# A change to a kernel

A Trainium2 kernel in raw Bass for eight cores. Each change is traced through the code before it is run; then its result is given, and at the end why.

## The inputs

From the reference program:

~~~python
D_MODEL = 2048
BATCH = 1
SEQ = 512
DEPTH = 1
CHUNK = 64
Q_BLOCK = 128
HEAD_DIM = 128
N_HEADS_TOTAL = D_MODEL // HEAD_DIM
N_MEM_HEADS = 4
N_FOX_HEADS = (N_HEADS_TOTAL - N_MEM_HEADS) // 2
N_GDN_HEADS = N_HEADS_TOTAL - N_MEM_HEADS - N_FOX_HEADS
FOX_W = N_FOX_HEADS * HEAD_DIM
GDN_W = N_GDN_HEADS * HEAD_DIM
MEM_W = N_MEM_HEADS * HEAD_DIM
MIX_W = FOX_W + GDN_W + MEM_W
MEM_LEN = 256
CONV_WIDTH = 4
FF_DIM = -(-8 * D_MODEL // (3 * 256)) * 256
NORM_EPS = 1e-6
_SIZES = (FOX_W, FOX_W, FOX_W, N_FOX_HEADS,
          3 * GDN_W, GDN_W, N_GDN_HEADS, N_GDN_HEADS,
          MEM_W)
IN_COLS = sum(_SIZES)
SPLITS = tuple(int(s) for s in np.cumsum(_SIZES)[:-1])
kernel_name = "hymba_fox_gdn_memory_layer"
_drawn_inputs = setup_inputs
def setup_inputs(seed: int = 0) -> dict:
    key = jax.random.key(seed)
    ks = jax.random.split(key, 24)
    nrm = lambda k, shape, s: jax.random.normal(k, shape, jnp.float32) * s
    gain = lambda k, shape: 1.0 + 0.02 * jax.random.normal(k, shape, jnp.float32)
    dt = jnp.exp(jax.random.uniform(ks[9], (DEPTH, N_GDN_HEADS), jnp.float32,
                                    minval=math.log(1e-3), maxval=math.log(1e-1)))
    return {
        "x": nrm(ks[0], (BATCH, SEQ, D_MODEL), 1.0),
        "mem": nrm(ks[1], (BATCH, MEM_LEN, D_MODEL), 1.0),
        "norm_mix": gain(ks[2], (DEPTH, D_MODEL)),
        "w_in": nrm(ks[3], (DEPTH, D_MODEL, IN_COLS), D_MODEL ** -0.5),
        "fox_f_bias": 2.0 + 0.1 * jax.random.normal(ks[4], (DEPTH, N_FOX_HEADS), jnp.float32),
        "fox_q_norm": gain(ks[5], (DEPTH, HEAD_DIM)),
        "fox_k_norm": gain(ks[6], (DEPTH, HEAD_DIM)),
        "gdn_conv": nrm(ks[7], (DEPTH, CONV_WIDTH, 3 * GDN_W), CONV_WIDTH ** -0.5),
        "gdn_a_log": jnp.log(jax.random.uniform(ks[8], (DEPTH, N_GDN_HEADS), jnp.float32, minval=1.0, maxval=16.0)),
        "gdn_dt_bias": dt + jnp.log(-jnp.expm1(-dt)),
        "gdn_out_norm": gain(ks[10], (DEPTH, HEAD_DIM)),
        "mem_norm": gain(ks[11], (DEPTH, D_MODEL)),
        "w_mem_kv": nrm(ks[12], (DEPTH, D_MODEL, 2 * MEM_W), D_MODEL ** -0.5),
        "mem_q_norm": gain(ks[13], (DEPTH, HEAD_DIM)),
        "mem_k_norm": gain(ks[14], (DEPTH, HEAD_DIM)),
        "w_out": nrm(ks[15], (DEPTH, MIX_W, D_MODEL), MIX_W ** -0.5),
        "norm_ffn": gain(ks[16], (DEPTH, D_MODEL)),
        "w_gate_up": nrm(ks[17], (DEPTH, D_MODEL, 2 * FF_DIM), D_MODEL ** -0.5),
        "w_down": nrm(ks[18], (DEPTH, FF_DIM, D_MODEL), FF_DIM ** -0.5),
    }
def setup_inputs(seed=0):
    import zlib
    import numpy as np
    out = dict(_drawn_inputs(seed))
    spreads = {}
    factors = {'norm_mix': 3.78,
     'fox_f_bias': 109.816,
     'fox_q_norm': 8.0,
     'fox_k_norm': 8.0,
     'gdn_out_norm': 6.664,
     'mem_norm': 8.0,
     'mem_q_norm': 8.0,
     'mem_k_norm': 8.0,
     'norm_ffn': 11.683}
    for name, (base, spread) in spreads.items():
        noise = np.random.default_rng([zlib.crc32(name.encode()), seed]).standard_normal(out[name].shape)
        drawn = base * np.exp(spread * noise) if base else spread * noise
        out[name] = __import__('jax').numpy.asarray(drawn.astype(out[name].dtype))
    for name, factor in factors.items():
        out[name] = (out[name] * factor).astype(out[name].dtype)
    return out
~~~

## The kernel

This version passes the check below. Parts that the changes do not touch are left out, as marked.

~~~python
from contextlib import ExitStack
from dataclasses import dataclass
import numpy as np
import concourse.bass as bass
from concourse import mybir
F32 = mybir.dt.float32
F32R = mybir.dt.float32r
ALU = mybir.AluOpType
ACT = mybir.ActivationFunctionType
AX = mybir.AxisListType
P = 128
N_CORES = 8
D_MODEL = 2048
SEQ = 512
OWN = SEQ // N_CORES
# ... lines 16 to 18 left out
CHUNK = 64
# ... lines 20 to 30 left out
NCH = SEQ // CHUNK
assert OWN == CHUNK
ROW_G = N_FOX
N_PAIRS = N_GDN // 2
# ... lines 35 to 40 left out
NG = N_FOX + 2 * N_GDN
# ... lines 42 to 53 left out
SLOT = 1024
SCRATCH = 256
UPG = KD // 2
VPG = 2 * UPG
OUT_UNIT0 = N_GROUPS * UPG
# ... lines 59 to 65 stand in the diff
    if v == N_OUT_VISITS - 1:
        return range(early, N_OUT)
    at = lambda i: 2 * i if i <= PREP_UNITS else min(early, 2 * PREP_UNITS + (i - PREP_UNITS) // 2)
    return range(at(v), at(v + 1))
FFN_UNIT0 = OUT_UNIT0 + N_OUT
N_CHUNKS = FF // 512
N_CG = D_MODEL // 512
RAW = 4
RAW_BIG = 8
SPL = 3
# ... lines 76 to 89 left out
GU_END = [max(i for i, p in enumerate(FFN) if p[0] == "gu" and p[1] == c) for c in range(N_CHUNKS)]
# ... lines 91 to 97 left out
N_PROJ = sum(b[0] < OUT_UNIT0 for b in BLOCKS)
EARLY_PLACES = ["extra0", "extra1", "own0", "own1", "ring1", "spare", "own2"]
# ... lines 100 to 113 left out
BLOCK_OF = {u: i for i, b in enumerate(BLOCKS) for u in b}
CONST = {}
def const_array():
    t = np.arange(P)
    r, c = t[:, None] % CHUNK, np.arange(CHUNK)[None, :]
# ... lines 119 to 130 left out
    at = 0
# ... lines 132 to 144 left out
PAR = {}
# ... lines 146 to 152 left out
def build(nc, x, mem, w_proj, w_out, w_gate_up, w_down, const, gate_mats, par, mask, keep, carry, gate_rows, out):
    ctx = ExitStack()
    with ctx:
        at = [1024 + SCRATCH]
        def place(name, cols, dt=F32, offset=None):
            if offset is None:
                offset = at[0]
                at[0] += -(-4 * cols // 32) * 32
            return nc.alloc_sbuf_tensor_at(name, [P, cols], dt, offset=offset)
        x_at = at[0]
# ... lines 163 to 168 left out
        split_at = at[0]
# ... lines 170 to 172 left out
        assert at[0] - split_at == 4 * 3 * 2 * SLOT
        m_at = at[0]
# ... lines 175 to 187 left out
        res_at = at[0] - 4 * TT * D_MODEL
# ... lines 189 to 200 left out
        qs, q2, q_sq2, orn = (pair_of(part_of(2 * OWN)) for _ in range(4))
        a_sb, dqk = (part_of(OWN) for _ in range(2))
        o_sq = qs.rearrange("p a t -> p (a t)")
        work = place("work", 6 * SLOT)
# ... lines 205 to 212 stand in the diff
        lt = work[:, 5632:6144].rearrange("p (c j) -> p c j", c=NCH)
        cin_k, cin_v = res_t[:, 0:SEQ + HALO], res_t[:, SEQ + HALO:2 * (SEQ + HALO)]
        @dataclass
        class HeadTiles:
# ... lines 217 to 231 left out
        early_tiles = HeadTiles(cols_of(work, 2048, SEQ), cols_of(work, 2560, SEQ), cols_of(work, 4096, OWN + SEQ),
                                cols_of(work, 4672, OWN), cols_of(work, 3072, OWN + SEQ), cols_of(work, 5120, SEQ),
                                cols_of(work, 3648, TT * OWN), cols_of(work, 0, SEQ))
# ... lines 235 to 239 left out
        h_gain = work[:, 0:1024].rearrange("p (k t) -> p k t", k=KD)
        gu_tok, silu_gate = work[:, 1024:1536], work[:, 1536:1792].rearrange("p (f t) -> p f t", f=4)
        h_sq = [work[:, 1792 + 512 * i:2304 + 512 * i] for i in range(2)]
        fold = work[:, 2816:2944]
        keep_t = work[0:NG, 5120:5632]
        rows, carry_t = work[0:NG, 1024:1536], work[0:NG, 1536:2048]
        gate_m = work[:, 3072:4096].rearrange("p (i c) -> p i c", i=8)
        mem_in = work[:, 1024:1024 + MT * D_MODEL].rearrange("p (t c) -> p t c", t=MT)
# ... lines 248 to 251 left out
        gz = work[0:NG, 0:SEQ]
        gl = work[0:NG, SEQ:2 * SEQ]
        nc_row_t = place("nc_row", SEQ)
        nc_row = nc_row_t[0:OWN]
        gb_row = place("gb_row", SEQ)[:, :].rearrange("p (c j) -> p c j", c=NCH)
# ... lines 257 to 260 left out
        K = {n: cst[:, a:b] for n, (a, b) in CONST.items()}
# ... lines 262 to 265 left out
        A = {n: prm[:, a:b] for n, (a, b) in PAR.items()}
        gate_w = A["gate_w"].rearrange("p (k c) -> p k c", k=KD)
        conv_w = A["conv"].rearrange("p (s h j) -> p s h j", s=3, h=N_GDN)
# ... lines 269 to 275 left out
        coef = small(1)
# ... lines 277 to 282 left out
        kdf = small(nc8).rearrange("p (h c) -> p h c", h=N_PAIRS)
# ... lines 284 to 298 left out
        q_root = small(1 + N_MEM)
        comb = small(2)
        assert at[0] <= 224 * 1024, at[0]
        psum = ctx.enter_context(nc.psum_tensor("psum", [P, 8 * 512], F32))
# ... lines 303 to 309 stand in the diff
        two = lambda t, i: t[:, 2 * SLOT * i:2 * SLOT * i + 2 * SLOT]
        places = {f"big{i}": two(big_raw, i // 2 + RAW_BIG // 2 * (i % 2)) for i in range(RAW_BIG)}
        places |= {"spare": two(res_t, 3), "own2": two(own_raw, 0)}
        for i in range(2):
# ... lines 314 to 317 left out
        def sem(name):
            if name not in sems:
                sems[name] = ctx.enter_context(nc.semaphore(name))
            return sems[name]
# ... lines 322 to 350 left out
        def head_visit(t):
            out_ = []
            for n, (kind, h) in enumerate(GROUPS):
# ... lines 354 to 356 left out
                if 0 <= v < (GDN_VISITS if kind == "gdn" else 16):
                    out_.append((n, kind, h, v))
            return out_
# ... lines 360 to 368 stand in the diff
            return 10 if n < N_GROUPS - 1 else 9
        def turn_visit(n):
            return 13 if n < N_GROUPS - 1 else 11
# ... lines 372 to 382 left out
        def own_ready_for(eng, what, h):
            eng.wait_ge(sem("own_ready"), 1 + max(i for i, (w, h0) in enumerate(OWN_COLS) if w == what and h0 <= h))
        def bcl(ap, n):
            return ap.unsqueeze(2).to_broadcast([ap.shape[0], ap.shape[1], n])
        block = ctx.enter_context(nc.Block())
        @block.sync
        def _(sp):
# ... lines 390 to 415 left out
            first, early = N_PROJ + len(EARLY_PLACES), N_PROJ - 8
            for b in [*range(early), *range(N_PROJ, first), *range(early, N_PROJ), *range(first, len(BLOCKS))]:
# ... lines 418 to 426 left out
        def _(pe):
            mm = nc.tensor.matmul
# ... lines 429 to 486 left out
            def own_mms(u, g, k, a):
                hi, lo = w_tiles(u, a, a + OWN_W)
                dst = bank[0][:, 0:OWN_W]
                if OWN_COLS[g][0] == "gq":
                    ts_ = slice(SEQ - P, SEQ)
                    mm(dst, x_hi[:, k, ts_], hi, start=(k == 0), stop=False)
                    mm(dst, x_hi[:, k, ts_], lo, start=False, stop=False)
                    return mm(dst, x_lo[:, k, ts_], hi, start=False, stop=(k == KD - 1))
# ... lines 495 to 497 left out
            def own_turn(i):
                pe.wait_ge(sem("own_copied"), i + 1)
                pe.wait_ge(sem("const_in"), 16)
                for j in range(2):
                    if OWN_COLS[i][0] == "gq":
                        dst, fold = bank[0][:, j * P:j * P + OWN + HALO], K["ident"][:, P - OWN - HALO:P]
                    else:
                        dst, fold = bank[0][:, j * OWN:j * OWN + OWN], K["ident64"]
                    last = mm(dst, own_tok[:, j * HD:j * HD + HD], fold, start=True, stop=True)
# ... lines 507 to 536 left out
                last.then_inc(unit_done, 1)
            def banks_free(n):
                if n == 0:
                    pe.wait_ge(sem("gate_exps"), 1)
# ... lines 541 to 548 stand in the diff
                tl = tiles_of(n)
                pe.wait_ge(sem("sq_ready"), refined(n) + 1)
                if kind == "fox":
                    mm(T[0][:, OWN0:SEQ], K["ones"], tl.q_sq, start=True, stop=True)
                else:
                    mm(T[0][0:OWN, 0:1], tl.q_sq, K["ones"][:, 0:1], start=True, stop=True)
                nk = MEM_LEN if kind == "mem" else SEQ
                mm(T[1][:, 0:nk], ones_r[:, :], k_sq_hi[:, 0:nk], start=True, stop=False)
                mm(T[1][:, 0:nk], ones_r[:, :], k_sq_lo[:, 0:nk], start=False, stop=True) \
                    .then_inc(sem("ssq_ready"), 1)
            def mem_side(n, h, v):
# ... lines 560 to 563 left out
                if v == 7:
                    for t in range(MT):
                        last = nc.tensor.transpose(T[2][:, t * P:t * P + P], tl.v_all[:, t * P:t * P + P], K["ident"])
                    last.then_inc(sem("tok_ready"), 1)
                if v == 8:
# ... lines 569 to 571 left out
                    mm(T[0][0:OWN, 0:MEM_LEN], mq[:, h, :], tl.k_all[:, 0:MEM_LEN], start=True, stop=True) \
                        .then_inc(sem("mem_scores"), 1)
                if v == turn_visit(n):
                    pe.wait_ge(sem("mem_probs"), h + 1)
                    for i in range(MT):
                        last = nc.tensor.transpose(T[1][:, i * OWN:i * OWN + OWN], tl.pr[:, i * P:i * P + P],
                                                   K["ident"][0:OWN, 0:OWN])
                    last.then_inc(sem("mem_turned_p"), 1)
                if v == turn_visit(n) + 1:
                    pe.wait_ge(sem("mem_pt"), h + 1)
                    pe.wait_ge(sem("vtok_ready"), refined(n) + 1)
                    for i in range(MT):
                        last = mm(T[2][:, 0:OWN], tl.vtok[:, i, :], tl.pt[:, i * OWN:i * OWN + OWN], start=(i == 0),
                                  stop=(i == MT - 1))
                    last.then_inc(sem("mem_pv"), 1)
            def fox_side(n, h, v):
# ... lines 588 to 591 left out
                if v == 7:
                    for t in range(TT):
                        last = nc.tensor.transpose(T[2][:, t * P:t * P + P], tl.v_all[:, t * P:t * P + P], K["ident"])
                    last.then_inc(sem("tok_ready"), 1)
                if v == 8:
                    pe.wait_ge(sem("qn_ready"), refined(n) + 1)
                    pe.wait_ge(sem("kn_ready"), refined(n) + 1)
                    mm(T[0][0:OWN, :], tl.qn, tl.k_all, start=True, stop=True).then_inc(sem("fox_scores"), 1)
# ... lines 600 to 605 left out
                if v == turn_visit(n) + 1:
                    pe.wait_ge(sem("fox_pt"), h + 1)
                    pe.wait_ge(sem("vtok_ready"), refined(n) + 1)
                    for i in range(TT):
                        last = mm(T[2][:, 0:OWN], tl.vtok[:, i, :], tl.pt[:, i * OWN:i * OWN + OWN], start=(i == 0),
                                  stop=(i == TT - 1))
                    last.then_inc(sem("fox_pv"), 1)
            def gdn_side(n, h, v):
# ... lines 614 to 616 left out
                rows = [slice(64 * a, 64 * a + 64) for a in range(2)]
                if v == 3:
# ... lines 619 to 621 left out
                    for c in range(NCH):
                        for a in range(2):
                            last = mm(T[2][rows[a], 64 * c:64 * c + 64], k2[:, c, a], k2[:, c, a], start=True, stop=True)
                    last.then_inc(sem("gram_ready"), 1)
                    for c in range(NCH):
                        nc.tensor.transpose(T[c // 4][:, c % 4 * P:c % 4 * P + P],
                                                   k2[:, c].rearrange("p a t -> p (a t)"), K["ident"])
                if v == 5:
# ... lines 630 to 632 left out
                    for c in range(NCH):
                        last = nc.tensor.transpose(bank[3 + 4 * (c // 4)][:, c % 4 * P:c % 4 * P + P],
                                                   v2[:, c].rearrange("p a t -> p (a t)"), K["ident"])
                    last.then_inc(sem("v_turned"), 1)
                l, second = level(v)
                if 1 <= l <= 5 and not second:
# ... lines 639 to 641 left out
                    else:
                        pe.wait_ge(sem("inv_updated"), 5 * p + l - 1)
                    for c in range(NCH):
                        for s in rows:
                            last = mm(y_ps[s, 64 * c:64 * c + 64], coup[s, (l - 1) % 2, c], inv[s, 0, c], start=True, stop=True)
                    last.then_inc(sem("y_ready"), 1)
                    if l == 1:
                        pe.wait_ge(sem("v_scaled"), p + 1)
                        for a in range(2):
                            last = mm(at_ps[rows[a], :], k2[:, NCH - 1, a], q2[:, a], start=True, stop=True)
                        last.then_inc(sem("at_ready"), 1)
                if 1 <= l <= 5 and second:
                    pe.wait_ge(sem("y_copied"), 5 * p + l)
                    if l == 1:
                        pe.wait_ge(sem("at_scaled"), p + 1)
                    for c in range(NCH):
                        for s in rows:
# ... lines 659 to 679 stand in the diff
                    pe.wait_ge(sem("b_copied"), NCH * p + NCH - c)
                    if c == NCH - 1:
                        pe.wait_ge(sem("k_scaled"), p + 1)
                    if c > 0:
                        for a, s in enumerate(rows):
                            last = mm(q_ps[a], kbg[s, c], b_sb[s, c], start=True, stop=True)
                        last.then_inc(sem("q_ready"), 1)
                    else:
                        for i in range(NCH):
# ... lines 689 to 695 stand in the diff
            def out_unit(j):
                u, (i, hf) = OUT_UNIT0 + j, OUT[j]
                kind, h = MIX[i]
                pe.wait_ge(sem(kind + "_mixed"), h // 2 + 1 if kind == "gdn" else h + 1)
# ... lines 700 to 733 left out
            for hf in range(2):
                pe.wait_ge(sem("h_added"), hf + 1)
                for b in range(4):
                    last = nc.tensor.transpose(bank[4 + hf][:, P * b:P * b + P], resid[hf][:, P * b:P * b + P], K["ident"])
                last.then_inc(sem("h_turned"), 1)
            def h_sum():
                pe.wait_ge(sem("part_sq"), 2)
                pe.wait_ge(sem("fold_made"), 1)
                mm(bank[7][:, 0:1], fold, ss2[:, 0:1], start=True, stop=False)
                mm(bank[7][:, 0:1], fold, ss2[:, 1:2], start=False, stop=True).then_inc(sem("ss2_sum"), 1)
# ... lines 744 to 768 left out
        def _(act):
# ... lines 770 to 775 left out
            def hi_half(u):
# ... lines 777 to 783 left out
                fn(w_hi[:, s:s + unit_cols(u)], raw_unit(u), ACT.Copy).then_inc(hi_done, 1)
# ... lines 785 to 807 left out
            def x_split(k):
                act.wait_ge(sem("x_turned"), k + 1)
                fn(x_hi[:, k, :], x_bank(k), ACT.Copy, scale=A["norm_mix"][:, k:k + 1]).then_inc(sem("x_hi_done"), 1)
            def mem_split(j):
                act.wait_ge(sem("mem_turned"), j + 1)
                for k in (2 * j, 2 * j + 1):
                    fn(um_hi[:, k, :], mem_bank(j)[:, (k % 2) * 256:(k % 2) * 256 + 256], ACT.Copy,
                       scale=A["mem_norm"][:, k:k + 1]).then_inc(sem("mem_hi_done"), 1)
            def take_k(n, kind, h):
# ... lines 817 to 820 left out
                fn(dst, bank[1][:, 0:w], ACT.Copy).then_inc(sem("bank1_taken"), 1)
            def own_copy(g):
# ... lines 823 to 825 left out
                fn(own_tok, bank[0][:, 0:OWN_W], ACT.Copy).then_inc(sem("own_copied"), 1)
            def own_take(i):
# ... lines 828 to 836 left out
                fn(dst, src, ACT.Silu if what == "z" else ACT.Copy).then_inc(sem("own_ready"), 1)
                if what == "z":
                    roots_table()
            def squares(n, kind, h):
# ... lines 841 to 851 left out
                fn(k_sq_hi[:, 0:nk], tl.k_sq[:, 0:nk], ACT.Copy).then_inc(sem("sq_hi_done"), 1)
            def factors(n, kind):
# ... lines 854 to 860 left out
                inv_root(q_root[0:OWN, n:n + 1], T[0][0:OWN, 0:1], 1.0 / HD).then_inc(sem("rn_ready"), 1)
            def mem_side(n, h, v):
# ... lines 863 to 867 left out
                if v == exp_visit(n):
                    act.wait_ge(sem("mem_max"), h + 1)
                    fn(tl.pr[:, 0:MEM_LEN], T[0][0:OWN, 0:MEM_LEN], ACT.Exp, scale=q_root[0:OWN, n:n + 1], bias=nmx,
                       accum_out=rsum).then_inc(sem("mem_exp"), 1)
                if v == turn_visit(n):
                    act.wait_ge(sem("mem_turned_p"), h + 1)
                    fn(tl.pt[:, 0:MT * OWN], T[1][:, 0:MT * OWN], ACT.Copy).then_inc(sem("mem_pt"), 1)
            def fox_side(n, h, v):
# ... lines 876 to 886 left out
                if v == exp_visit(n):
                    act.wait_ge(sem("fox_max"), h + 1)
                    fn(tl.pr, tl.pr, ACT.Exp, bias=nmx, accum_out=rsum).then_inc(sem("fox_exp"), 1)
                if v == turn_visit(n):
                    act.wait_ge(sem("fox_turned_p"), h + 1)
                    fn(tl.pt, T[1][:, 0:TT * OWN], ACT.Copy).then_inc(sem("fox_pt"), 1)
            def gdn_side(n, h, v):
                p, a = divmod(h, 2)
                if v == 0 and a == 0:
# ... lines 896 to 899 left out
                    for i in range(2):
                        act.dma_start(gb_row[64 * i:64 * i + 64].rearrange("p c j -> p (c j)"),
# ... lines 902 to 904 left out
                if v == 2:
                    act.wait_ge(sem("conv_step"), 3 * TAPS * h + 2 * TAPS)
                    fn(q2[:, a], q2[:, a], ACT.Silu)
                    fn(k2[:, :, a], k2[:, :, a], ACT.Silu).then_inc(sem("k_silu"), 1)
# ... lines 909 to 914 left out
                if v == 5:
                    act.wait_ge(sem("ss_ready"), p + 1)
                    fn(k_ln, k_ss, ACT.Ln, bias=eps).then_inc(sem("k_ln"), 1)
                    act.wait_ge(sem("f_args"), p + 1)
                    fn(f_exp, f_arg, ACT.Exp)
# ... lines 920 to 926 stand in the diff
                    act.wait_ge(sem("k_silu"), h + 1)
                    fn(q_sq2, q2, ACT.Square, scale=HD * EPS ** 0.5)
                l, second = level(v)
# ... lines 930 to 955 stand in the diff
                fn(gl, gl, ACT.Ln, bias=K["ones"][0:NG, 0:1]).then_inc(sem("gate_ln"), 1)
            def gate_factors():
                act.wait_ge(sem("gate_sums"), 1)
                act.dma_start(mask_t, mask).then_inc(sem("mask_in"), 16)
                act.wait_ge(sem("gate_sums_read"), 1)
                fn(egl, bank[5][:, 6 * n4:8 * n4].rearrange("p (j t h) -> p j t h", j=2, t=TT), ACT.Exp)
                fn(kdf, g_suffix, ACT.Exp).then_inc(sem("gate_exps"), 1)
            for k in range(4):
                x_split(k)
            for t in range(OUT_VISIT0 + N_OUT_VISITS):
# ... lines 966 to 975 left out
                if t == 4:
                    act.wait_ge(sem("wg_clear"), 1)
                    fn(wg[:, :, 0:NG], gate_w, ACT.Copy).then_inc(sem("gate_w_hi"), 1)
# ... lines 979 to 986 left out
                if t == VPG:
                    act.wait_ge(sem("gates_ready"), 1)
                    fn(gz, bank[3][WG_LO:WG_LO + NG, :], ACT.Copy).then_inc(sem("gates_low"), 1)
# ... lines 990 to 995 left out
                if t == VPG + 3:
                    act.wait_ge(sem("rows_summed"), 1)
                    act.dma_start(gate_rows[0:NG, :], rows).then_inc(sem("rows_stored"), 16)
# ... lines 999 to 1019 left out
            for c in range(N_CHUNKS):
# ... lines 1021 to 1023 left out
                fn(gu_tok, bank[c % 2], ACT.Copy, scale=r2).then_inc(sem("gu_copied"), 1)
# ... lines 1025 to 1030 left out
        def _(dve):
            tt, ts, stt, copy = (nc.vector.tensor_tensor, nc.vector.tensor_scalar, nc.vector.scalar_tensor_tensor,
# ... lines 1033 to 1038 left out
            def lo_half(u):
# ... lines 1040 to 1043 left out
                tt(w_lo[:, s], raw_unit(u), w_hi[:, s].bitcast(F32), ALU.subtract).then_inc(lo_done, 1)
# ... lines 1045 to 1054 left out
            def take_v(n, kind, h):
# ... lines 1056 to 1063 left out
                copy(dst, bank[2][:, 0:w]).then_inc(sem("bank2_taken"), 1)
# ... lines 1065 to 1079 left out
            def scale_probs(kind, n, h, w):
# ... lines 1081 to 1083 left out
                ts(pr[:, 0:w], pr[:, 0:w], rrec, None, ALU.mult).then_inc(sem(kind + "_probs"), 1)
            def mem_side(n, h, v):
# ... lines 1086 to 1090 left out
                if v == 7:
                    dve.wait_ge(sem("tok_ready"), refined(n) + 1)
                    copy(tl.vtok[:, 0:MT, :].rearrange("p t d -> p (t d)"), T[2][:, 0:MEM_LEN]).then_inc(sem("vtok_ready"), 1)
                if v == 9:
                    dve.wait_ge(sem("mem_scores"), h + 1)
                    link(nc.vector.tensor_reduce(mx, T[0][0:OWN, 0:MEM_LEN], AX.X, ALU.max))
                    stt(nmx, mx, -1.0, q_root[0:OWN, n:n + 1], ALU.mult, ALU.mult).then_inc(sem("mem_max"), 1)
                if v == exp_visit(n) + 1:
                    scale_probs("mem", n, h, MEM_LEN)
                if v == turn_visit(n) + 1:
                    dve.wait_ge(sem("mem_pv"), h + 1)
                    copy(mix[:, MIX.index(("mem", h)), :], T[2][:, 0:OWN]).then_inc(sem("mem_mixed"), 1)
            def fox_side(n, h, v):
                tl = tiles_of(n)
                if v == NORM + 1:
                    refine_roots(n, "fox")
                    stt(tl.qn, fq[:, h, :], comb[:, 1:2], tl.q_sq, ALU.mult, ALU.mult).then_inc(sem("qn_ready"), 1)
                if v == 6:
                    dve.wait_ge(sem("nc_row_in"), 16 * (h + 1))
                    dve.wait_ge(sem("mask_in"), 16)
                    tt(tl.ncb, mask_t, nc_row, ALU.subtract).then_inc(sem("ncb_ready"), 1)
                if v == 7:
                    dve.wait_ge(sem("tok_ready"), refined(n) + 1)
                    copy(tl.vtok.rearrange("p t d -> p (t d)"), T[2]).then_inc(sem("vtok_ready"), 1)
                if v == 8:
                    dve.wait_ge(sem("ncb_ready"), h + 1)
                    dve.wait_ge(sem("fox_scores"), h + 1)
                    link(nc.vector.tensor_tensor_reduce(tl.pr, T[0][0:OWN, :], tl.ncb, 1.0, -3e38, ALU.add, ALU.max, mx))
                    ts(nmx, mx, -1.0, None, ALU.mult).then_inc(sem("fox_max"), 1)
                if v == exp_visit(n) + 1:
                    scale_probs("fox", n, h, SEQ)
                if v == turn_visit(n) + 1:
                    dve.wait_ge(sem("fox_pv"), h + 1)
                    copy(mix[:, MIX.index(("fox", h)), :], T[2][:, 0:OWN]).then_inc(sem("fox_mixed"), 1)
            def inv_turn():
                flat = [inv[:, w].rearrange("p c j -> p (c j)") for w in range(2)]
                return nc.vector.transpose(flat[0], flat[1])
            def conv(n, h, v):
# ... lines 1129 to 1138 left out
                for step in range(4 * v, 4 * v + 4) if v < 2 else range(2 * v + 4, 2 * v + 6):
                    j, s = order[step]
                    w = conv_w[:, s, h, j:j + 1]
                    src, dst = ((gq[:, h, j:j + OWN], q2[:, a]), (by_chunk(cin_k[:, j:j + SEQ]), k2[:, :, a]),
                                (by_chunk(cin_v[:, j:j + SEQ]), v2[:, :, a]))[s]
                    if j == 0:
                        ins = ts(dst, src, w, None, ALU.mult)
                    else:
                        dve.wait_ge(sem("conv_step"), 3 * TAPS * h + order.index((j - 1, s)) + 1)
                        ins = stt(dst, src, w, dst, ALU.mult, ALU.add)
                    ins.then_inc(sem("conv_step"), 1)
            def gdn_side(n, h, v):
# ... lines 1151 to 1155 left out
                wide = lambda ap: ap.unsqueeze(1).to_broadcast([P, NCH, CHUNK])
                gram = T[2].rearrange("p (c j) -> p c j", c=NCH)
                if v == 4:
                    dve.wait_ge(sem("gram_ready"), p + 1)
                    link(tt(lt, gram, wide(K["ident64"]), ALU.mult))
                    nc.vector.tensor_reduce(k_ss, lt, AX.X, ALU.add).then_inc(sem("ss_ready"), 1)
                if v == 5:
                    dve.wait_ge(sem("k_ln"), p + 1)
                    if p == 0:
                        dve.wait_ge(sem("gate_exps"), 1)
# ... lines 1166 to 1172 stand in the diff
                    tt(lt, gram, dec, ALU.mult).then_inc(sem("lt_ready"), 1)
                    dve.wait_ge(sem("lt_ready"), p + 1)
                    link(tt(inv[:, 1], lt, wide(K["pair0"]), ALU.mult))
                    link(tt(inv[:, 1], wide(K["ident64"]), inv[:, 1], ALU.subtract))
                    inv_turn().then_inc(sem("inv0_turned"), 1)
                    dve.wait_ge(sem("v_turned"), p + 1)
                    for i in (1, 0):
                        cs = slice(4 * i, 4 * i + 4)
                        last = tt(vb[:, cs], bank[3 + 4 * i].rearrange("p (c d) -> p c d", c=4), bcl(f_exp[:, 1, cs], HD), ALU.mult)
                    last.then_inc(sem("v_scaled"), 1)
                    for i in range(2):
                        cs = slice(4 * i, 4 * i + 4)
                        last = tt(kbg[:, cs], T[i].rearrange("p (c d) -> p c d", c=4), bcl(f_exp[:, 0, cs], HD), ALU.mult)
                    last.then_inc(sem("k_scaled"), 1)
                if v == 7:
                    dve.wait_ge(sem("at_ready"), p + 1)
                    dve.wait_ge(sem("qg_exp"), p + 1)
                    tt(a_sb, at_ps, dqk, ALU.mult).then_inc(sem("at_scaled"), 1)
                l, second = level(v)
                if 1 <= l <= 5 and second:
                    dve.wait_ge(sem("xy_ready"), 5 * p + l)
                    x = part(inv[:, 1], l, False)
                    xy = xy_ps.rearrange("p (c g j) -> p c g j", c=NCH, j=1 << l)
                    last = tt(x, x, xy, ALU.subtract)
# ... lines 1197 to 1199 left out
                    last.then_inc(sem("inv_updated"), 1)
                if v in Q_AT:
                    c = Q_AT.index(v)
                    if c > 0:
# ... lines 1204 to 1206 left out
                        for i in range(2):
                            if c == NCH - 1:
                                last = tt(qs[:, i], qs[:, i], q_ps[i], ALU.subtract)
                            else:
# ... lines 1211 to 1217 stand in the diff
                    for i in range(2):
                        last = tt(mix[:, MIX.index(("gdn", 2 * p + i)), :], o_ps[i], orn[:, i], ALU.mult)
                    last.then_inc(sem("gdn_mixed"), 1)
            for t in range(TT):
# ... lines 1222 to 1224 left out
                ts(tokens[:, t, :], tokens[:, t, :], rx[:, tc], None, ALU.mult).then_inc(sem("x_normed"), 1)
# ... lines 1226 to 1228 left out
            stt(comb[:, 0:1], A["mem_q"], SCALE, A["mem_k"], ALU.mult, ALU.mult)
            link(stt(comb[:, 1:2], A["fox_q"], SCALE, A["fox_k"], ALU.mult, ALU.mult))
            def gates_abs():
                dve.wait_ge(sem("gates_low"), 1)
                link(tt(gz, bank[3][0:NG, :], gz, ALU.add))
# ... lines 1234 to 1242 stand in the diff
            def gate_sums():
                dve.wait_ge(sem("gate_sums"), 1)
                for q in range(3):
                    sums = bank[5][:, 2 * q * n4:2 * q * n4 + 2 * n4].rearrange("p (f t h a) -> p a h t f", f=2, t=TT, a=2)
                    for a in range(2):
                        ps = slice(64 * a, 64 * a + 64)
                        last = copy(g3[ps, q].rearrange("p h (t f) -> p h t f", f=2), sums[ps, a])
                last.then_inc(sem("gate_sums_read"), 1)
                dve.wait_ge(sem("gate_sums_read"), 1)
                tt(gb_sum, g_cum, ln_beta, ALU.add)
                link(ts(ngc, g_cum, -1.0, None, ALU.mult))
            for k in range(4):
                x_split(k)
            for t in range(OUT_VISIT0 + N_OUT_VISITS):
# ... lines 1257 to 1266 left out
                if t == 5:
                    dve.wait_ge(sem("gate_w_hi"), 1)
                    tt(wg[:, :, WG_LO:WG_LO + NG], gate_w, wg[:, :, 0:NG].bitcast(F32), ALU.subtract) \
                        .then_inc(sem("gate_w_split"), 1)
                    dve.wait_ge(sem("rm_ready"), 1)
                    for m in range(MT):
                        ts(mem_in[:, m, :], mem_in[:, m, :], rm[:, m:m + 1], None, ALU.mult).then_inc(sem("mem_normed"), 1)
# ... lines 1274 to 1279 left out
                if t == VPG + 2:
                    dve.wait_ge(sem("gate_logs"), 1)
                    dve.wait_ge(sem("carry_in"), 16)
                    nc.vector.tensor_tensor_scan(rows, carry_t, gl, 0.0, ALU.mult, ALU.add).then_inc(sem("rows_summed"), 1)
                if t == VPG + 6:
                    dve.wait_ge(sem("gates_turned"), 1)
                    copy(ga.rearrange("p t c -> p (t c)"), bank[3][:, 0:TT * NG]).then_inc(sem("gates_by_token"), 1)
# ... lines 1287 to 1290 left out
            for hf in range(2):
                dve.wait_ge(unit_done, FFN_UNIT0 - 1 + hf)
                tt(resid[hf], bank[hf], resid[hf], ALU.add).then_inc(sem("h_added"), 1)
            for hf in range(2):
                dve.wait_ge(sem("h_turned"), hf + 1)
                ks = slice(8 * hf, 8 * hf + 8)
                gain = A["norm_ffn"][:, ks].rearrange("p (q b) -> p q b", q=2).unsqueeze(3).to_broadcast([P, 2, 4, OWN])
                tt(h_gain[:, ks, :].rearrange("p (q b) t -> p q b t", q=2),
                   bank[4 + hf].rearrange("p (b q t) -> p q b t", b=4, q=2), gain, ALU.mult).then_inc(sem("h_gained"), 1)
            dve.wait_ge(sem("r2_ready"), 1)
            refine(r2, r_work[:, 0:1], bank[7][:, 0:1], EPS * D_MODEL, 1.0 / D_MODEL).then_inc(sem("r2_refined"), 1)
            for c in range(N_CHUNKS):
                dve.wait_ge(sem("gate_silu"), c + 1)
                turned = bank[2 + c % 2].rearrange("p (f s t) -> p f s t", f=4, s=2)
                tt(act_prod[:, c % 2], turned[:, :, 1, :], silu_gate, ALU.mult).then_inc(sem("act_mult"), 1)
            for hf in range(2):
                dve.wait_ge(unit_done, N_UNITS - 4 * (1 - hf))
                tt(resid[hf], bank[4 + hf], resid[hf], ALU.add).then_inc(sem("out_added"), 1)
        @block.gpsimd
        def _(pool):
            tt, copy = nc.gpsimd.tensor_tensor, nc.gpsimd.tensor_copy
            def norm_k(n):
                tl = tiles_of(n)
                pool.wait_ge(sem("roots_refined"), refined(n) + 1)
                tt(tl.k_all, tl.k_all, tl.k_sq, ALU.mult).then_inc(sem("kn_ready"), 1)
            def squares_lo(n, kind):
                nk = MEM_LEN if kind == "mem" else SEQ
                pool.wait_ge(sem("sq_hi_done"), refined(n) + 1)
                tt(k_sq_lo[:, 0:nk], tiles_of(n).k_sq[:, 0:nk], k_sq_hi[:, 0:nk].bitcast(F32), ALU.subtract).then_inc(sem("sq_ready"), 1)
# ... lines 1320 to 1327 left out
            def couple(p, l):
                tt(coup[:, (l - 1) % 2], lt, K[f"pair{l}"].unsqueeze(1).to_broadcast([P, NCH, CHUNK]), ALU.mult) \
                    .then_inc(sem("coup_ready"), 1)
            def gdn_side(n, h, v):
                p, a = divmod(h, 2)
                if v == 0 and h == 0:
                    pool.wait_ge(unit_done, UPG * (1 + N_MEM))
                    nc.gpsimd.memset(cin_k[:, 0:HALO], 0.0)
                    nc.gpsimd.memset(cin_v[:, 0:HALO], 0.0).then_inc(sem("pads_zero"), 1)
                if v == 3 and a == 0:
# ... lines 1338 to 1345 stand in the diff
                    return
                if v == 6:
                    pool.wait_ge(sem("qg_exp"), p + 1)
                    pool.wait_ge(sem("k_silu"), h + 1)
                    tt(qs, q2, gq_row, ALU.mult).then_inc(sem("qg_ready"), 1)
# ... lines 1351 to 1360 left out
            for k in range(KD):
                pool.wait_ge(sem("x_split"), k + 1)
                copy(x_own[:, k, 0:OWN], x_hi[:, k, OWN0:].bitcast(F32))
                copy(x_own[:, k, OWN:P], x_lo[:, k, OWN0:].bitcast(F32)).then_inc(sem("x_own_ready"), 1)
            pool.wait_ge(sem("par_in"), 16)
            pool.wait_ge(sem("const_in"), 16)
            copy(ones_r[:, :], K["ones"]).then_inc(sem("ones_ready"), 1)
            for t in range(OUT_VISIT0 + N_OUT_VISITS):
                g, start = divmod(t, VPG)
                if start == 1 and 0 < g <= N_OWN and OWN_COLS[g - 1][0] == "z":
                    pool.wait_ge(sem("own_ready"), g)
                    z = zg[:, OWN_COLS[g - 1][1]:OWN_COLS[g - 1][1] + 2, :]
                    nc.gpsimd.tensor_scalar(z, z, A["gdn_out"], 1.0, ALU.mult, ALU.mult).then_inc(sem("zg_ready"), 1)
# ... lines 1374 to 1376 left out
            copy(fold[:, 0:OWN], K["ident64"])
            copy(fold[:, OWN:P], K["ident64"]).then_inc(sem("fold_made"), 1)
def kernel(x, mem, norm_mix, w_in, fox_f_bias, fox_q_norm, fox_k_norm, gdn_conv, gdn_a_log, gdn_dt_bias,
# ... lines 1380 to 1384 left out
    tiles = lambda v: np.asarray(v)[0].reshape(-1, P).T
    rows = lambda *v: np.concatenate(v + (np.zeros(P - NG, np.float32),)).reshape(P, 1)
    zeros, ones = np.zeros(N_GDN, np.float32), np.ones(N_GDN, np.float32)
    gate_cols = np.concatenate([a["w_in"][:, C_FF:C_FF + N_FOX], a["w_in"][:, C_GA:C_GA + 2 * N_GDN]], 1)
    parts = dict(
# ... lines 1390 to 1393 left out
        gate_bias=rows(np.asarray(fox_f_bias)[0], np.asarray(gdn_dt_bias)[0], zeros),
        gate_sign=rows(-ones, ones, -ones),
        a_log=rows(zeros, np.asarray(gdn_a_log)[0], zeros),
# ... lines 1397 to 1439 left out
~~~

## The check

Each version is built for the chip and then run in the instruction-level simulator with its race detector on. The run must end, and the outputs must be finite and agree with the reference within bounds. A version can fail by a data race, a semaphore race, a deadlock, NaN or inf, wrong values, a read of memory that it has not written, or a refusal by the build. The simulator fills memory that was never written with NaN and refuses most reads of bytes that still belong to an earlier tile.

## Change 1, to the kernel above

~~~diff
--- before.py
+++ after.py
@@ -59,7 +59,7 @@
 OUT_VISIT0 = VPG * N_GROUPS
 N_OUT = 2 * KD
 PREP_UNITS = 6
-GDN_VISITS = 43
+GDN_VISITS = 37
 N_OUT_VISITS = GDN_VISITS
 def out_units(v):
     early = N_OUT - 4
@@ -205,8 +205,10 @@
         kv2 = work[:, 0:2048].rearrange("p (s a t) -> p s a t", a=2, t=CHUNK)
         k2, v2 = kv2[:, 0:NCH], kv2[:, NCH:2 * NCH]
         vb = work[:, 1024:2048].rearrange("p (c d) -> p c d", c=NCH)
+        k_tok = work[:, 0:1024].rearrange("p (c d) -> p c d", c=NCH)
         kbg = work[:, 2048:3072].rearrange("p (c d) -> p c d", c=NCH)
         coup = work[:, 3072:4096].rearrange("p (l c j) -> p l c j", l=2, c=NCH)
+        m_t = work[:, 3072:4096].rearrange("p (a c j) -> p a c j", a=2, c=NCH)
         inv = work[:, 4096:5120].rearrange("p (w c j) -> p w c j", w=2, c=NCH)
         yb = work[:, 5120:5632].rearrange("p (c j) -> p c j", c=NCH)
         dec = b_sb = yb
@@ -303,7 +305,7 @@
         bank = [psum[:, 512 * b:512 * b + 512] for b in range(8)]
         T = bank[4:7]
         y_ps, xy_ps, at_ps = T[2], bank[7][:, 0:256], bank[7][:, 256:256 + OWN]
-        a_ps, b_ps = bank[3][:, 0:OWN], bank[3][:, OWN:2 * OWN]
+        b_ps = bank[3][:, OWN:2 * OWN]
         q_ps = [bank[3][:, 2 * OWN:3 * OWN], bank[7][:, 0:OWN]]
         o_ps = [bank[3][:, 3 * OWN:4 * OWN], bank[7][:, OWN:2 * OWN]]
         or_ps = bank[7][:, P:2 * P]
@@ -360,9 +362,8 @@
         def refined(n):
             return sum(kind != "gdn" for kind, _ in GROUPS[:n])
         NORM = 4
-        A_AT = [37 - 3 * c for c in range(NCH - 1)] + [7]
-        B_AT = [38 - 3 * c for c in range(NCH - 1)] + [17]
-        Q_AT = [39 - 3 * c for c in range(NCH - 1)] + [18]
+        B_AT = [32 - 2 * c for c in range(NCH - 1)] + [17]
+        Q_AT = [33 - 2 * c for c in range(NCH - 1)] + [18]
         def level(v):
             return (v - 5) // 2, (v - 5) % 2
         def exp_visit(n):
@@ -541,8 +542,7 @@
                     pe.wait_ge(sem("ones_ready"), 1)
                 elif GROUPS[n - 1][0] == "gdn":
                     pairs = GROUPS[n - 1][1] // 2 + 1
-                    pe.wait_ge(sem("k_scaled"), pairs)
-                    pe.wait_ge(sem("y_copied"), 5 * pairs)
+                    pe.wait_ge(sem("m_copied"), 2 * pairs)
                 else:
                     pe.wait_ge(sem(GROUPS[n - 1][0] + "_mixed"), GROUPS[n - 1][1] + 1)
             def norms(n, kind):
@@ -659,21 +659,18 @@
                             xy = xy_ps[s, 32 * c:32 * c + 32].rearrange("p (g j) -> p g j", j=1 << l)
                             last = mm(xy, yb[s, c], part(inv[s, 1, c], l, False), start=True, stop=True)
                     last.then_inc(sem("xy_ready"), 1)
-                if v in A_AT[:NCH - 1]:
-                    c = A_AT.index(v)
-                    pe.wait_ge(sem("q_new"), (NCH - 1) * p + NCH - 1 - c)
-                    for a in range(2):
-                        last = mm(a_ps[rows[a], :], k2[:, c, a], qs[:, a], start=True, stop=True)
-                    last.then_inc(sem("a_ready"), 1)
                 if v in B_AT:
                     c = B_AT.index(v)
                     if c == NCH - 1:
                         pe.wait_ge(sem("inv_updated"), 5 * p + 5)
                         pe.wait_ge(sem("at_scaled"), p + 1)
+                        for s in rows:
+                            last = mm(b_ps[s, :], inv[s, 1, c], a_sb[s, :], start=True, stop=True)
                     else:
-                        pe.wait_ge(sem("a_copied"), (NCH - 1) * p + NCH - 1 - c)
-                    for s in rows:
-                        last = mm(b_ps[s, :], inv[s, 1, c], a_sb[s, :], start=True, stop=True)
+                        pe.wait_ge(sem("m_copied"), 2 * p + 2)
+                        pe.wait_ge(sem("q_new"), (NCH - 1) * p + NCH - 1 - c)
+                        for a in range(2):
+                            last = mm(b_ps[rows[a], :], m_t[:, a, c], qs[:, a], start=True, stop=True)
                     last.then_inc(sem("b_ready"), 1)
                 if v in Q_AT:
                     c = Q_AT.index(v)
@@ -689,7 +686,14 @@
                             for a, s in enumerate(rows):
                                 last = mm(o_ps[a], vb[s, i], b_sb[s, i], start=(i == 0), stop=(i == NCH - 1))
                         last.then_inc(sem("o_ready"), 1)
-                if v == 40:
+                if v == 18:
+                    pe.wait_ge(sem("inv_scaled"), p + 1)
+                    pe.wait_ge(sem("k_tok"), p + 1)
+                    for c in range(NCH - 1):
+                        for a, s in enumerate(rows):
+                            last = mm(T[a][:, 64 * c:64 * c + 64], k_tok[s, c], inv[s, 0, c], start=True, stop=True)
+                    last.then_inc(sem("m_ready"), 1)
+                if v == 34:
                     pe.wait_ge(sem("o_squared"), p + 1)
                     mm(or_ps, K["ones"], q_sq2.rearrange("p a t -> p (a t)"), start=True, stop=False)
                     mm(or_ps, K["ones"], o_sq, start=False, stop=True).then_inc(sem("or_sum"), 1)
@@ -920,7 +924,7 @@
                     act.wait_ge(sem("dec_arg"), p + 1)
                     fn(dec, dec, ACT.Exp).then_inc(sem("decay"), 1)
                 if v == 6:
-                    act.wait_ge(sem("gb_masked"), p + 1)
+                    act.wait_ge(sem("gb_masked"), 2 * p + 2)
                     fn(dqk, dqk, ACT.Exp, bias=ngc[:, p, NCH - 1:NCH])
                     act.wait_ge(sem("g_rows_in"), 64 * (p + 1))
                     fn(gq_row, gq_row, ACT.Exp).then_inc(sem("qg_exp"), 1)
@@ -930,26 +934,32 @@
                 if 1 <= l <= 5 and not second:
                     act.wait_ge(sem("y_ready"), 5 * p + l)
                     fn(yb.rearrange("p c j -> p (c j)"), y_ps, ACT.Copy).then_inc(sem("y_copied"), 1)
-                if v in A_AT[:NCH - 1]:
-                    c = A_AT.index(v)
-                    act.wait_ge(sem("a_ready"), (NCH - 1) * p + NCH - 1 - c)
-                    fn(a_sb, a_ps, ACT.Copy, scale=kdf[:, p, c:c + 1]).then_inc(sem("a_copied"), 1)
+                if v == 8:
+                    act.wait_ge(sem("at_ready"), p + 1)
+                    act.wait_ge(sem("k_scaled"), p + 1)
+                    for i in range(2):
+                        last = fn(k_tok[:, 4 * i:4 * i + 4], T[i].rearrange("p (c d) -> p c d", c=4), ACT.Copy)
+                    last.then_inc(sem("k_tok"), 1)
+                if v == 18:
+                    act.wait_ge(sem("m_ready"), p + 1)
+                    fn(m_t[:, 0, 0:NCH - 1], T[0][:, 0:64 * (NCH - 1)].rearrange("p (c j) -> p c j", j=CHUNK), ACT.Copy) \
+                        .then_inc(sem("m_copied"), 1)
                 if v in B_AT:
                     c = B_AT.index(v)
                     act.wait_ge(sem("b_ready"), NCH * p + NCH - c)
                     fn(b_sb[:, c], b_ps, ACT.Copy).then_inc(sem("b_copied"), 1)
-                if v == 40:
+                if v == 34:
                     act.wait_ge(sem("o_ready"), p + 1)
                     for i in range(2):
                         last = fn(o_sq[:, OWN * i:OWN * i + OWN], o_ps[i], ACT.Square)
                     last.then_inc(sem("o_squared"), 1)
-                if v == 41:
+                if v == 35:
                     act.wait_ge(sem("or_sum"), p + 1)
                     flat = orn.rearrange("p a t -> p (a t)")
                     link(fn(flat, or_ps, ACT.Ln, scale=1.0 / HD, bias=K["eps_o"]))
                     fn(flat, flat, ACT.Exp, scale=-0.5).then_inc(sem("or_ready"), 1)
             def gate_exps():
-                fn(coef, A["a_log"], ACT.Exp).then_inc(sem("rates"), 1)
+                fn(coef, A["a_log"], ACT.Exp)
                 act.wait_ge(sem("gate_abs"), 1)
                 link(fn(gl, gl, ACT.Exp, scale=-1.0))
                 act.wait_ge(sem("const_in"), 16)
@@ -1166,7 +1176,7 @@
                     tt(f_arg[:, 0], gb_sum[:, p], k_ln, ALU.subtract)
                     stt(f_arg[:, 1], k_ln, -0.5, ln_beta[:, p], ALU.mult, ALU.add).then_inc(sem("f_args"), 1)
                     dve.wait_ge(sem("f_args"), p + 1)
-                    dve.wait_ge(sem("gb_masked"), p + 1)
+                    dve.wait_ge(sem("gb_masked"), 2 * p + 2)
                     tt(dec, bcl(f_arg[:, 0], CHUNK), gb_row, ALU.subtract).then_inc(sem("dec_arg"), 1)
                 if v == 6:
                     dve.wait_ge(sem("decay"), p + 1)
@@ -1211,7 +1221,14 @@
                                 last = stt(qs[:, i], qs[:, i], egl[:, c % 2, c // 2, 2 * p + i:2 * p + i + 1], q_ps[i],
                                            ALU.mult, ALU.subtract)
                         last.then_inc(sem("q_new"), 1)
-                if v == 41:
+                if v == 17:
+                    dve.wait_ge(sem("inv_updated"), 5 * p + 5)
+                    tt(inv[:, 0], inv[:, 1], bcl(kdf[:, p], CHUNK), ALU.mult).then_inc(sem("inv_scaled"), 1)
+                if v == 19:
+                    dve.wait_ge(sem("m_ready"), p + 1)
+                    copy(m_t[:, 1, 0:NCH - 1], T[1][:, 0:64 * (NCH - 1)].rearrange("p (c j) -> p c j", j=CHUNK)) \
+                        .then_inc(sem("m_copied"), 1)
+                if v == 35:
                     dve.wait_ge(sem("or_ready"), p + 1)
                     dve.wait_ge(sem("zg_ready"), p + 1)
                     link(tt(orn, orn, zg[:, 2 * p:2 * p + 2], ALU.mult))
@@ -1234,9 +1251,8 @@
                 link(ts(gz, gz, A["gate_bias"][0:NG], A["gate_sign"][0:NG], ALU.add, ALU.mult))
                 stt(gl, gz, -1.0, gz, ALU.mult, ALU.max).then_inc(sem("gate_abs"), 1)
             def gates_log():
-                dve.wait_ge(sem("rates"), 1)
+                dve.wait_ge(sem("gate_ln"), 1)
                 link(ts(coef, coef, -1.0, None, ALU.mult))
-                dve.wait_ge(sem("gate_ln"), 1)
                 dve.wait_ge(sem("keep_in"), 16)
                 link(stt(gl, gz, 0.0, gl, ALU.max, ALU.add))
                 stt(gl, gl, coef[0:NG, :], keep_t, ALU.mult, ALU.mult).then_inc(sem("gate_logs"), 1)
@@ -1338,8 +1354,8 @@
                     if p > 0:
                         pool.wait_ge(sem("gdn_mixed"), p)
                     pool.wait_ge(sem("g_rows_in"), 64 * (p + 1))
-                    tt(dqk, gb_row[:, NCH - 1], K["neg_u"], ALU.add).then_inc(sem("dqk_arg"), 1)
-                    pool.wait_ge(sem("dqk_arg"), p + 1)
+                    tt(dqk, gb_row[:, NCH - 1], K["neg_u"], ALU.add).then_inc(sem("gb_masked"), 1)
+                    pool.wait_ge(sem("gb_masked"), 2 * p + 1)
                     tt(gb_row, gb_row, K["neg_l"].unsqueeze(1).to_broadcast([P, NCH, CHUNK]), ALU.subtract) \
                         .then_inc(sem("gb_masked"), 1)
                 if a == 0:
~~~

### Trace

1. The diff, hunk by hunk.
 - `GDN_VISITS` goes 43 → 37, and `N_OUT_VISITS` and `out_units` follow it.
 - New views: `k_tok` over work 0:1024, `m_t` over work 3072:4096.
 - `a_ps` is dropped from bank 3.
 - `A_AT` is removed; `B_AT` and `Q_AT` are re-timed.
 - `banks_free` waits on `m_copied` in place of `k_scaled` and `y_copied`.
 - PE: the a-matmuls go, b uses `m_t` and `qs`, M matmuls are added at v 18, and the norm sum moves to 34.
 - ACT: `gb_masked` count, `k_tok` copy at 8, `m_t` half 0 at 18, squares at 34, root at 35; `rates` is removed.
 - DVE: `gb_masked` count, `inv_scaled` at 17, `m_t` half 1 at 19, final at 35, `gates_log` waits only on `gate_ln`.
 - Pool: `dqk_arg` merges into `gb_masked`.

2. Visit count. `early = N_OUT - 4`, `N_OUT = 2 * KD`, and KD is 16 (`h_gain` is 1024 columns split into KD pieces of OWN = 64). So N_OUT = 32 and early = 28.
 - `at(i)` is 2i up to i = 6, then `min(28, 12 + (i - 6) // 2)`.
 - The last visit instead returns `range(early, N_OUT)`, that is 28..31.
 - First trips: v 0 gives 0,1; v 5 gives 10,11. A middle trip: at(20) = 19 and at(21) = 19, an empty range.
 - Before the change the last visit was 42, and at(42) = min(28, 30) = 28, so units 0..27 were covered by then.
 - Now the last visit is 36. v 35 gives range(at(35), at(36)), with at(35) = 12 + 29 // 2 = 26 and at(36) = 12 + 30 // 2 = 27, so unit 26 only. v 36 gives 28..31.
 - Does any visit return unit 27? at(37) = 27 and at(38) = 28, so v 37 would have returned it, but with `N_OUT_VISITS` = 37 the last visit is v 36. Out unit 27 is in no range.

3. What a lost unit does. The printed unit tail is `last.then_inc(unit_done, 1)`, and the DVE later runs `dve.wait_ge(unit_done, FFN_UNIT0 - 1 + hf)`, with FFN_UNIT0 = OUT_UNIT0 + 32.
 - With 31 out units issued, the count before the feed-forward part is at most OUT_UNIT0 + 31 = FFN_UNIT0 - 1. hf = 0 can pass.
 - hf = 1 needs FFN_UNIT0. The PE, before any FFN matmul, executes `pe.wait_ge(sem("h_added"), hf + 1)`; for hf = 1 that needs 2, whose second increment stands behind the DVE wait.
 - PE waits on DVE and DVE waits on PE. The calling line of `out_units` is left out, but the function is the only printed schedule of the out units.
 - If the splitting on ACT and DVE follows the same ranges, its counts are short as well, which can only stop the run earlier.

4. `k_tok` overwrites `k2`. Could a reader of k2 still be pending? The gram and transposes are issued at v 3, and the last read is the `at_ps` matmul at v 7. The ACT copy at 8 waits `at_ready` and `k_scaled`. The Trainium skill's TensorE page states that matmuls complete in program order, so `at_ready` covers the earlier reads. `k_scaled` also puts the DVE's read of T[0], T[1] before ACT's.

5. `m_t` over `coup`. The last coup reader is y at l = 5, v 15. M waits `inv_scaled`, which waits `inv_updated` 5p+5, behind the l = 5 xy result. The copies follow `m_ready`. T[0] goes to ACT and T[1] to DVE, separate banks, and the two 64-row halves of the PE array write one bank each, so no row tiles share a bank.

6. Arithmetic of M. Old: b = inv1ᵀ · (kdf · k·q). New: M[d,j] = Σ k_tok[t,d] · inv1[t,j] · kdf[t], then b = Mᵀq. The two are equal. Shapes: lhsT [64,128], rhs [64,64], output [128,64]; seven chunks take 448 columns of one 512-column bank. `bcl(kdf[:, p], CHUNK)` is [128,8,64], matching `inv[:, 0]`.

7. Counts in the recurrence, p = 0. B for c = 7 at v 17, Q at 18 gives `q_new` 1. B for c = 6 at v 20 waits 7 - 6 = 1; c = 3 at v 26 waits 4; c = 0 at v 32 waits 7, the last of c = 7..1. `m_copied` 2 needs ACT at 18 and DVE at 19, both before PE's v 20. Q for c = 0 is v 33, squares at 34, final at 35, inside 37 visits.

8. `m_copied` has two incrementing engines. Could a wait for 2p+2 be met by a wrong mix? ACT's increment for pair p+1 follows that pair's PE work, and PE has by then passed the wait for 2p+2. Each wait therefore needs both increments of its pair.

9. `banks_free`. T[2] lost `y_copied`, but M follows `inv_updated`, hence every y copy. The caller's visit is left out. A following head begins 16 visits after the pair's second head begins, so with `NORM` = 4 PE would reach its norms near v 20, where DVE's copy at 19 needs only PE's v 18.

10. `gb_masked`. Pool adds 1 after dqk, waits 2p+1, then adds 1 after gb_row. ACT and DVE wait 2p+2, which covers dqk and gb_row together.

11. `coef`. Exp on ACT precedes two gl activations, the last incrementing `gate_ln`. The Trainium skill's PSUM page calls the ScalarE queue strict FIFO. The linked first activation orders the middle as well, so DVE's read of coef after `gate_ln` finds it written.

12. Weighing. The M rewrite and its semaphores hold up in steps 4 to 11. The schedule hole in steps 2 and 3 does not depend on timing: out unit 27 disappears, `unit_done` stays one short, and the DVE's second residual add and the PE's wait on `h_added` should stop each other. Unit 27's missing product would also make values wrong, but the run is not expected to reach an output. The forecast is a hang.

Verdict before the run: it deadlocks (chance of passing: 4 in 100).

### Result

The version deadlocked.

~~~text
DeadlockException: Deadlock detected!
simulate(): machine quiescent with 29 timeline(s) still parked — deadlock:
  core 0 I-371: parked on SemWait { wait: SyncWait { sync_type: semaphore, id: 126, ant_name: Some("unit_done"), wait_mode: sem_ge_imm, wait_value: Some(160), wait_reg: None }, receive_overhead_ns: 0 }
  core 0 I-4224: parked on SemWait { wait: SyncWait { sync_type: semaphore, id: 202, ant_name: Some("h_added"), wait_mode: sem_ge_imm, wait_value: Some(2), wait_reg: None }, receive_overhead_ns: 29 }
  core 0 I-6194: parked on SemWait { wait: SyncWait { sync_type: semaphore, id: 202, ant_name: Some("h_added"), wait_mode: sem_ge_imm, wait_value: Some(2), wait_reg: None }, receive_overhead_ns: 8 }
[cut]
~~~

## Trying a fix

Steps 2 and 3 found this fault. With `GDN_VISITS = 37`, `out_units` returns out unit 27 at no visit. `unit_done` therefore never reaches 160 (`FFN_UNIT0`), which I-371 waits for and which the DVE's wait for hf = 1 needs too, and the waits of I-4224 and I-6194 for `h_added` 2 park behind that wait of the DVE. The last visit must start at `at(v)`.

~~~diff
--- before.py
+++ after.py
@@ -64,8 +64,6 @@
 def out_units(v):
     early = N_OUT - 4
-    if v == N_OUT_VISITS - 1:
-        return range(early, N_OUT)
     at = lambda i: 2 * i if i <= PREP_UNITS else min(early, 2 * PREP_UNITS + (i - PREP_UNITS) // 2)
-    return range(at(v), at(v + 1))
+    return range(at(v), N_OUT if v == N_OUT_VISITS - 1 else at(v + 1))
 FFN_UNIT0 = OUT_UNIT0 + N_OUT
 N_CHUNKS = FF // 512
~~~

Visit 35 returns unit 26 and visit 36 now returns 27 to 31, so all 32 out units run once and in order, and `unit_done` can reach 160. No earlier visit changes. The last visit holds five units instead of four, and left-out splitting code may assume four. The deadlock may also have hidden a race or wrong values in the new `m_t` path, though steps 4 to 10 found that path ordered. A pass is more likely than not. Chance of passing: 77 in 100.

The patched version passed the check.

The run confirms that one unit was missing and that the new `m_t` path passes in the simulator; the patched version was not run on a chip. The patch cures the fault and adds no wait. It gives up only unit 27's turn before the last visit.

## Why change 1 failed

The rule comes from the code: the ranges of all visits together have to cover every unit once, so the last visit's special range has to begin where the range before it ends; a later start skips units and an earlier one repeats them. With 43 visits `at(i)` reached `early` at i = 38, well before the last visit, and that slack protected the fixed start. The waits are the kernel's own semaphores, so a chip would hang too (not run).

The trace in hindsight. The forecast was right, and steps 2 and 3 decided it.

One remark in step 1 is false: `gates_log` does not wait only on `gate_ln`, because `dve.wait_ge(sem("keep_in"), 16)` stays in it. Nothing in the forecast rests on that remark.

Step 9 rested on the left-out caller of `norms`, and step 3 on the left-out caller of `out_units`. The patched version keeps the M rewrite, `k_tok`, `m_copied` and the `gb_masked` counts, so the simulator raises no objection to what steps 4 to 11 examined; that settles nothing for a chip.

To carry over. When a change shortens a schedule, recompute the work ranges of its last two visits: a special case for the final visit must begin exactly where the previous visit's range ends.
